# Transformer trunk with attention, state-space layer and mixture-of-experts for 256 tokens

A Trainium2 kernel in raw Bass, and a series of changes to it. Each change is traced through the code, then its result is given.

The kernel runs attention, a dense feed-forward layer, a state-space layer and a routed expert layer over 256 tokens, with activations held channel by channel in SBUF. The sync engine streams weight pieces into a 14-piece `ring`; in the expert part it loads entries of two pieces' width into seven ring slots and two slots of `more`, and each slot's semaphore counts its loads in steps of 16. For the experts, PE gathers routed tokens through PSUM, the Scalar engine copies them to `hg`, and the Pool engine moves one block of 32 tokens at a time into `hbuf`. The Pool, PE, Scalar and Vector engines pass each block along by `hbuf_ready`, `gu_done`, `silu_ready`, `e_hid`, `hidT_ready`, `down_done` and `acc_done`, over seven rounds of 512 hidden columns. Cumulative block counts per expert are read at run time from `items`, and the sync engine reuses a slot once `gu_done` or `down_done` shows that its last reader has finished.

## The inputs

The reference program's inputs, by name, type and shape:

~~~text
x: float32 [1, 256, 1024]
c: float32 [1, 1024]
positions: int32 [1, 256]
mod_w: float32 [2, 1024, 6144]
mod_b: float32 [2, 6144]
norm_mix_g: float32 [2, 1024]
norm_ffn_g: float32 [2, 1024]
ev_w_in: float32 [1, 1024, 3072]
ev_conv_w: float32 [1, 3, 512]
ev_w_out: float32 [1, 1024, 1024]
ffn_w_gate: float32 [1, 1024, 2816]
ffn_w_up: float32 [1, 1024, 2816]
ffn_w_down: float32 [1, 2816, 1024]
ssm_a_re: float32 [1, 64, 64]
ssm_a_im: float32 [1, 64, 64]
ssm_log_step: float32 [1, 64]
ssm_b_re: float32 [1, 64, 64, 16]
ssm_b_im: float32 [1, 64, 64, 16]
ssm_c_re: float32 [1, 64, 16, 64]
ssm_c_im: float32 [1, 64, 16, 64]
ssm_d: float32 [1, 1024]
glu_w: float32 [1, 1024, 2048]
glu_b: float32 [1, 2048]
moe_router_w: float32 [1, 1024, 8]
moe_router_b: float32 [1, 8]
moe_w_gate: float32 [1, 8, 1024, 3584]
moe_w_up: float32 [1, 8, 1024, 3584]
moe_w_down: float32 [1, 8, 3584, 1024]
final_norm_g: float32 [1024]
~~~

## The kernel

This version passes the check below. Parts that the changes do not touch are left out, as marked.

~~~python
from contextlib import ExitStack
import numpy as np
import concourse.bass as bass
from concourse import mybir
ALU = mybir.AluOpType
ACT = mybir.ActivationFunctionType
AX = mybir.AxisListType
F32 = mybir.dt.float32
I32 = mybir.dt.int32
P = 128
D = 1024
T = 256
NC = D // P
EPS = 1e-6
HEADS, HEAD = 8, 64
D_FF = 2816
D_FFE = 3584
EXPERTS = 8
FB = 256
FF_UNITS = D_FF // FB
ROUND = 512
ROUNDS = D_FFE // ROUND
BLK = 32
LEAST = 2
SLOT = 128
UPTO = [min(8 * (e + 1), 14 + 2 * e) if e else 8 for e in range(EXPERTS)]
MOST = UPTO[-1]
GATHERS = MOST * BLK // SLOT
GATHERED = [-(-n * BLK // SLOT) for n in UPTO]
GATHER_AT = [range(GATHERED[e - 1] if e else 0, GATHERED[e]) for e in range(EXPERTS)]
GU, DN = 2, 1
STEP = GU + DN
PAIRS = ROUNDS * EXPERTS * STEP
assert T <= 8 * BLK and MOST == 2 * T // BLK + LEAST * (EXPERTS - 2)
GROUPS, GCH, STATES = 64, 16, 64
LB = P // GCH
KB = T // LB
TILES = GROUPS * STATES // P
BATCHES = 4
BT = TILES // BATCHES
RING = 14
PIECE = 2048
W_IN, W_OUT, SSM, GLU = 12, 4, 3 * BATCHES, 8
MORE, MORE_AT = 2, EXPERTS * STEP
MOD_GROUPS = 24
GAP_MODS, ROUTER_MODS = range(19, 22), range(22, MOD_GROUPS)
DENSE = 2 * GAP_MODS.stop + W_IN + W_OUT + 3 * FF_UNITS
PRE = DENSE + SSM + GLU + 2 * len(ROUTER_MODS)
C_ID, C_ROT, C_ONE, C_TRI, C_BIAS, C_IOTA, C_REV, C_INV = 0, 240, 368, 496, 624, 1008, 1136, 1152
C_EPS, C_QUAD = 1153, 1154
C_THR, C_E1, C_E32, C_SID = 1155, 1161, 1169, 1185
C_SEL = 1213
C_ALL = 1341
K_C, K_MODB, K_GAIN, K_CONV, K_D, K_GLUB, K_ARE, K_AIM, K_LS, K_RB, K_RW = 0, 8, 104, 144, 156, 164, 180, 212, 244, 276, 292
K_ALL = 356
MAGIC = 12582912.0
PI_LOW = 3.1415925
def two_pi_parts():
    full = 2 * np.pi
    first = 6.28125
    second = float(np.float32(np.round((full - first) * 2 ** 20) / 2 ** 20))
    return first, second, float(np.float32(full - first - second))
# ... lines 63 to 78 left out
PLAN = side_plan()
USE = {(kind, i, s): use for steps in PLAN.values() for kind, i, s, use in steps}
LATE_AT = {n: i for n, steps in PLAN.items() for kind, i, _, _ in steps if kind == "rows"}
assert list(LATE_AT.values()) == list(range(MOD_GROUPS // 2, GAP_MODS.start))
SIDE_USES = sum(2 if kind == "param" and i != 2 else 1 for steps in PLAN.values() for kind, _, i, _ in steps)
ROW_USES = [use for (kind, _, _), use in USE.items() if kind == "rows"]
def psum_count(use):
    return use + 1 - sum(u < use for u in ROW_USES)
def stream_order():
    def mod(a, b):
        return [("mod", i) for i in range(2 * a, 2 * b)]
    order = mod(0, 4) + [("in", w) for w in range(W_IN)] + mod(4, 10) + [("out", w) for w in range(W_OUT)] + mod(10, 12)
    def side(n):
        return [p for kind, g, _, _ in PLAN.get(n, []) if kind == "rows" for p in mod(g, g + 1)]
    for f in range(FF_UNITS):
        order += [("gate", f)] + side(3 * f) + [("up", f)] + side(3 * f + 1)
        if f:
            order += [("down", f - 1)] + side(3 * f + 2)
    return order + [("down", FF_UNITS - 1)] + mod(GAP_MODS.start, GAP_MODS.stop)
def pair_plan():
    plan, last, queue = [], {}, list(range(RING // 2))
    for n in range(PAIRS):
        if n < RING // 2:
            s = n
        elif MORE_AT <= n < MORE_AT + MORE:
            s = RING // 2 + n - MORE_AT
            queue.append(s)
        else:
            s = queue.pop(0)
            queue.append(s)
        plan.append((s, last.get(s)))
        last[s] = n
    return plan
PAIR_PLAN = pair_plan()
ORDER = stream_order()
AT = {key: n for n, key in enumerate(ORDER)}
assert len(ORDER) == DENSE
def trunk_kernel(nc, xt_in, pos_in, cols_in, consts_in, ssm_in, dense_in, expert_in, ssm_scr, out):
    ctx = ExitStack()
    with ctx:
        def sb(name, cols, dt=F32):
            return ctx.enter_context(nc.sbuf_tensor(name, [P, cols], dt))
        def sem(name):
            return ctx.enter_context(nc.semaphore(name))
        PS = ctx.enter_context(nc.psum_tensor("PS", [P, 8, 512], F32))
        ring = sb("ring", RING * PIECE)
        buf_b = sb("buf_b", NC * T)
        arena = sb("arena", MOST * 256 + MORE * 2 * PIECE + 1612 + MOST * 256)
        buf_a = arena[:, 0:2048]
        buf_h = arena[:, 2048:4096]
# ... lines 129 to 140 left out
        def chunked(b):
            return b.rearrange("p (c t) -> p c t", c=NC)
        A, B, H = chunked(buf_a), chunked(buf_b[:, :]), chunked(buf_h)
        def resid(k):
            return A if k < 2 else B
        def scratch(k):
            return B if k < 2 else A
# ... lines 148 to 154 left out
        def swap16(rows, a, b):
            at = C_SEL + 32 * (2 * a + b)
            return consts[rows, at:at + 32]
        o = 0
        def take(n):
            nonlocal o
            o += n
            assert o <= 10240
            return work[:, o - n:o]
# ... lines 164 to 187 left out
        def take(n):
            nonlocal o
            o += n
            assert o <= 1612
            return extra[:, o - n:o]
# ... lines 193 to 201 left out
        def gain(k):
            return cols[:, K_GAIN + 8 * k:K_GAIN + 8 * k + 8]
        def part(k, which):
            at = 48 * (k // 2) + 24 * (k % 2) + 8 * which
            return modc[:, at:at + 8]
# ... lines 207 to 209 left out
        def row_late(n):
            at = NC * 32 + P * (1 + n % 4)
            return ssm_par[:, at:at + P]
# ... lines 213 to 230 left out
        (y_laid, yd_ready, gelu_ready, sig_ready,) = [sem(n) for n in "y_laid yd_ready gelu_ready sig_ready".split()]
        (logits_turned, logits_taken, logits_ready, htm_psum, htm_ready, picked_ready, gap_ready,) = [sem(n) for n in "logits_turned logits_taken logits_ready htm_psum htm_ready picked_ready gap_ready".split()]
        (pick_exp, pos_ready, items_ready, places_ready, sel_ready,) = [sem(n) for n in "pick_exp pos_ready items_ready places_ready sel_ready".split()]
        (e_gather, hg_ready, spread_ready, spread_psum, reps_ready, more_full0, more_full1) = [sem(n) for n in "e_gather hg_ready spread_ready spread_psum reps_ready more_full0 more_full1".split()]
        (hbuf_ready, gu_done, silu_ready, e_hid, hidT_ready,) = [sem(n) for n in "hbuf_ready gu_done silu_ready e_hid hidT_ready".split()]
        (down_done, acc_done, part_zeroed, gate_part, gt_ready,) = [sem(n) for n in "down_done acc_done part_zeroed gate_part gt_ready".split()]
        (e_scat, e_x, final_ready,) = [sem(n) for n in "e_scat e_x final_ready".split()]
        (out_stored,) = [sem(n) for n in "out_stored".split()]
        def slot(n):
            return ring[:, (n % RING) * PIECE:(n % RING + 1) * PIECE]
        def expert_at(rnd, e):
            return (rnd * EXPERTS + e) * STEP
        def pair_slot(n):
            s = PAIR_PLAN[n][0]
            if s < RING // 2:
                return ring[:, 2 * s * PIECE:(2 * s + 2) * PIECE]
            s -= RING // 2
            return more[:, 2 * s * PIECE:(2 * s + 2) * PIECE]
        def pair_sem(n):
            s = PAIR_PLAN[n][0]
            return ring_full[2 * s] if s < RING // 2 else (more_full0, more_full1)[s - RING // 2]
        def pair_full(n):
            s = PAIR_PLAN[n][0]
            dense_uses = sum(m % RING == 2 * s for m in range(PRE)) if s < RING // 2 else 0
            return pair_sem(n), 16 * (dense_uses + sum(PAIR_PLAN[m][0] == s for m in range(n + 1)))
        def mod_cell(g):
            return PS[:, 6 + g // 4 % 2, g % 4 * P:(g % 4 + 1) * P]
        def gap_cell(n):
            return PS[:, 3, n * P:(n + 1) * P]
        def blocks_upto(eng, experts=range(EXPERTS)):
            return [eng.value_load(items[0:1, e:e + 1], min_val=LEAST * (e + 1), max_val=UPTO[e]) for e in experts]
        block = ctx.enter_context(nc.Block())
        @block.sync
        def _(sp):
            def load(n, src):
                if n >= RING:
                    sp.wait_ge(piece_done, n - RING + 1)
                sp.dma_start(slot(n), src).then_inc(ring_full[n % RING], 16)
            for n in range(DENSE):
                load(n, dense_in[n])
            sp.wait_ge(bt_spilled, 16 * BATCHES)
            sp.wait_ge(ct_spilled, 16 * BATCHES)
            sp.wait_ge(t_spilled, 16 * BATCHES)
            for n in range(SSM):
                load(DENSE + n, ssm_scr[n])
            for n in range(GLU):
                load(DENSE + SSM + n, dense_in[DENSE + n])
            for n in range(2 * len(ROUTER_MODS)):
                load(DENSE + SSM + GLU + n, dense_in[DENSE + GLU + n])
            def load_pair(n):
                sp.dma_start(pair_slot(n), expert_in[n]).then_inc(pair_sem(n), 16)
            for n in range(RING // 2):
                sp.wait_ge(piece_done, 1 + max(m for m in range(PRE) if m % RING in (2 * n, 2 * n + 1)))
                load_pair(n)
            sp.wait_ge(items_ready, 1)
            upto = blocks_upto(sp)
            for n in range(RING // 2, PAIRS):
                prior = PAIR_PLAN[n][1]
                if prior is None:
                    sp.wait_ge(e_gather, GATHERS)
                    sp.wait_ge(spread_psum, 1)
                else:
                    step, k = divmod(prior, STEP)
                    rnd, e = divmod(step, EXPERTS)
                    sp.wait_ge(gu_done if k < GU else down_done, upto[e] + upto[-1] * rnd)
                load_pair(n)
        AT_BT, AT_T, AT_CT = DENSE, DENSE + BATCHES, DENSE + 2 * BATCHES
        AT_GLU = DENSE + SSM
        @block.tensor
        def _(pe):
            used = [0]
            def piece():
                n = used[0]
                pe.wait_ge(ring_full[n % RING], 16 * (n // RING + 1))
                used[0] += 1
                return slot(n)
            def k_chunks(w):
                return w.rearrange("p (c n) -> p c n", c=NC)
            def sums(k, bank):
                for cp in range(4):
                    pe.wait_ge(squares_ready, 4 * k + cp + 1)
                    for c in (2 * cp, 2 * cp + 1):
                        mm = pe.matmul(PS[:, bank, 0:T], ones, scratch(k)[:, c, :], start=(c == 0), stop=(c == NC - 1))
                mm.then_inc(sumsq_ready, 1)
            def mod_rows(g, to, cond=cond32):
                for h in range(2):
# ... lines 317 to 321 left out
                    mm.then_inc(piece_done, 1)
            def spin(n, bank):
                for _ in range(n):
                    pe.matmul(PS[:, bank, 0:T], ident, consts[:, 0:T], start=True, stop=True)
            def dense(bank, moving, chunk_sem=None, chunk_base=0, chunks=1):
                w = k_chunks(piece())
                for j in range(2):
# ... lines 329 to 340 left out
            def rope(s):
                pe.wait_ge(proj_act, s + 1)
                if s >= 2:
                    pe.wait_ge(rope_ready, s - 1)
                src = (qT, kT)[s // 2]
                pe.matmul(PS[:, 3 + s % 2, :], rot, src[:, (s % 2) * 512:(s % 2 + 1) * 512], start=True,
                          stop=True).then_inc(rope_psum, 1)
# ... lines 348 to 418 left out
            def side_bank(u):
                if u >= 2:
                    pe.wait_ge(param_evac, u - 1)
                return 2 + u % 2
# ... lines 423 to 453 left out
            def segment(n):
                for kind, i, s, use in PLAN.get(n, []):
                    if kind == "param":
                        param_step(i, s, use)
                    else:
                        mod_rows(i, PS[:, side_bank(use), 0:P], cond_late)
# ... lines 460 to 519 left out
            def own(q, slot_, i):
                return PS[32 * i:32 * i + 32, 4 + q, slot_ * P:(slot_ + 1) * P]
# ... lines 522 to 565 left out
            M = r[5]
# ... lines 567 to 570 left out
            pe.matmul(PS[:, 2, 16:24], ones, M[:, 8:16], start=False, stop=True).then_inc(pos_ready, 1)
            def gather(g):
                pe.wait_ge(sel_ready, g + 1)
                if g >= 2:
                    pe.wait_ge(hg_ready, g - 1)
                bank = 6 - 2 * (g % 2)
                for c in range(NC):
                    for tt in range(2):
                        mm = pe.matmul(PS[:, bank + c // 4, (c % 4) * SLOT:(c % 4 + 1) * SLOT],
                                       h_tm[:, tt * D + c * P:tt * D + (c + 1) * P],
                                       sel[:, tt * MOST * BLK + g * SLOT:tt * MOST * BLK + (g + 1) * SLOT], start=(tt == 0), stop=(tt == 1))
                mm.then_inc(e_gather, 1)
            def spread_turn():
                pe.wait_ge(spread_ready, 1)
                pe.wait_ge(hg_ready, 4)
                for k in range(8):
                    mm = pe.transpose(PS[:, 4 + k // 4, (k % 4) * P:(k % 4 + 1) * P], spread[:, k * P:(k + 1) * P], ident)
                mm.then_inc(spread_psum, 1)
            def gate_up(at, fresh):
                for c in range(NC):
# ... lines 591 to 593 left out
                    for q in range(4):
                        mm = pe.matmul(PS[32 * q:32 * q + 32, 0, 0:256], hbuf[:, c * BLK:(c + 1) * BLK],
                                       w[:, q * 256:(q + 1) * 256], start=(c == 0), stop=(c == NC - 1))
                mm.then_inc(gu_done, 1)
            def e_down(at):
                for ch in range(4):
                    w = pair_slot(at + GU)[:, ch * D:(ch + 1) * D]
                    for q in range(4):
                        mm = pe.matmul(PS[32 * q:32 * q + 32, 1, 0:256], hidT[:, ch * BLK:(ch + 1) * BLK],
                                       w[:, q * 256:(q + 1) * 256], start=(ch == 0), stop=(ch == 3))
                mm.then_inc(down_done, 1)
            def scatter(first=False, last=False):
                for h in range(2):
                    for q in range(4):
                        rows = slice(BLK * q, BLK * q + BLK)
                        mm = pe.matmul(PS[:, 4 + q, h * T:(h + 1) * T], accb[rows, h * P:(h + 1) * P], gtb[rows, :],
                                       start=(first and h == 0), stop=last, skip_group_check=True)
                mm.then_inc(e_scat, 1)
            spin(3, 3)
            pe.wait_ge(htm_ready, 4)
            gather(0)
            pe.wait_ge(items_ready, 1)
            upto = blocks_upto(pe, range(EXPERTS // 2))
            gather(1)
            upto += blocks_upto(pe, range(EXPERTS // 2, EXPERTS))
            for rnd in range(ROUNDS):
                if rnd == ROUNDS - 1:
                    pe.wait_ge(part_zeroed, 1)
                    pe.wait_ge(reps_ready, 1)
                    scatter(first=True)
                for e in range(EXPERTS):
                    at = expert_at(rnd, e)
                    if rnd == 0 and e:
                        for g in GATHER_AT[e]:
                            gather(g)
                        if e == 3:
                            spread_turn()
                    if rnd == 0 and e == 0:
                        pe.wait_ge(hbuf_ready, 1)
                        gate_up(at, True)
                    else:
                        first = upto[-1] * rnd + upto[e - 1] if e else upto[-1] * rnd
                        pe.wait_ge(hbuf_ready, first + 1)
                        pe.wait_ge(e_hid, first)
                        gate_up(at, True)
                        pe.wait_ge(hidT_ready, first)
                        pe.wait_ge(acc_done, first)
                        e_down(at - STEP)
                        if e and rnd == ROUNDS - 1:
                            pe.wait_ge(gt_ready, upto[e - 1])
                            scatter()
                    pe.wait_ge(*pair_full(at + GU))
                    with pe.Fori(upto[e - 1] + 1 if e else 1, upto[e]) as j:
                        pe.wait_ge(hbuf_ready, j + upto[-1] * rnd + 1)
                        pe.wait_ge(e_hid, j + upto[-1] * rnd)
                        gate_up(at, False)
                        pe.wait_ge(hidT_ready, j + upto[-1] * rnd)
                        pe.wait_ge(acc_done, j + upto[-1] * rnd)
                        e_down(at)
                        if rnd == ROUNDS - 1:
                            pe.wait_ge(gt_ready, j)
                            scatter()
            pe.wait_ge(hidT_ready, upto[-1] * ROUNDS)
            pe.wait_ge(acc_done, upto[-1] * ROUNDS)
            e_down(expert_at(ROUNDS - 1, EXPERTS - 1))
            pe.wait_ge(gt_ready, upto[-1])
            scatter()
            pe.wait_ge(gt_ready, upto[-1] + 1)
            pe.wait_ge(acc_done, upto[-1] * ROUNDS + 1)
            scatter(last=True)
            spin(3, 2)
            sums(4, 0)
        @block.scalar
        def _(act):
            steps = [0]
            def copy(out_ap, in_ap):
                return act.activation(out_ap, in_ap, ACT.Copy)
            act.dma_start(cols[:, :], cols_in).then_inc(cols_loaded, 16)
            act.dma_start(consts[:, :], consts_in).then_inc(tables_loaded, 16)
            act.dma_start(buf_a, xt_in).then_inc(x_loaded, 16)
            act.wait_ge(cols_loaded, 16)
            act.activation(att_st[:, 0:8], cols[:, K_C:K_C + 8], ACT.Exp, scale=-1.0).then_inc(cond_exp, 1)
            act.activation(s_cols[0], cols[:, K_LS:K_LS + 32], ACT.Exp).then_inc(dt_ready, 1)
            def squares(k, wait):
                for cp in range(4):
                    wait(cp)
                    act.activation(scratch(k)[:, 2 * cp:2 * cp + 2, :], resid(k)[:, 2 * cp:2 * cp + 2, :],
                                   ACT.Square).then_inc(squares_ready, 1)
            def root(k, bank):
                act.wait_ge(sumsq_ready, k + 1)
                act.activation(stat[:, :], PS[:, bank, 0:T], ACT.Sqrt, scale=1.0 / D,
                               bias=consts[:, C_EPS:C_EPS + 1]).then_inc(rms_ready, 1)
            def shift(k, chunks=range(NC)):
                for c in chunks:
                    act.wait_ge(norm_ready, NC * k + c + 1)
                    act.activation(H[:, c, :], scratch(k)[:, c, :], ACT.Identity, bias=part(k, 0)[:, c:c + 1]).then_inc(h_ready, 1)
            def x_wait(k):
                return lambda cp: act.wait_ge(x_updated, 8 * (k - 1) + 2 * (cp + 1))
            act.wait_ge(x_loaded, 16)
            squares(0, lambda cp: None)
# ... lines 694 to 727 left out
            for h in range(HEADS):
# ... lines 729 to 733 left out
                copy(ptb[:, (h % 2) * 384:(h % 2 + 1) * 384], PS[:, (5, 0)[h % 2], 0:384]).then_inc(pt_ready, 1)
            squares(1, x_wait(1))
            root(1, 2)
            shift(1)
            def param_take(u, out_ap, n, view=None):
                act.wait_ge(param_psum, psum_count(u))
                src = PS[:, 2 + u % 2, 0:n]
                copy(out_ap, src if view is None else view(src)).then_inc(param_evac, 1)
            def param_step(q, s, use):
                if s in (0, 1):
# ... lines 744 to 766 left out
            for f in range(FF_UNITS):
                act.wait_ge(piece_done, AT["gate", f] + 1)
                if f:
                    act.wait_ge(hid_ready, f)
                act.activation(f_act, PS[:, 0, :], ACT.Silu).then_inc(gate_act, 1)
                for n in (3 * f, 3 * f + 1, 3 * f + 2) + ((3 * FF_UNITS,) if f == FF_UNITS - 1 else ()):
                    for kind, i, s, use in PLAN.get(n, []):
                        if kind == "param":
                            param_step(i, s, use)
                        else:
# ... lines 777 to 779 left out
                            copy(row_late(i), PS[:, 2 + use % 2, 0:P]).then_inc(param_evac, 1)
            squares(2, x_wait(2))
            root(2, 0)
            shift(2)
# ... lines 784 to 786 left out
            for q in range(BATCHES):
                act.wait_ge(piece_done, AT_BT + q + 1)
                for ri in range(2):
                    for g in range(2):
                        rows = slice(64 * g, 64 * g + 64)
                        copy(vbuf[rows, ri * 1024 + q * 256:ri * 1024 + (q + 1) * 256].rearrange("p (t k) -> p t k", t=BT),
                             PS[rows, 2 * (q % 2) + ri, :].rearrange("p (t g k) -> p t g k", t=BT, g=2)[:, :, g, :]
                             ).then_inc(v_ready, 1)
            for cp in range(4):
                act.wait_ge(yd_ready, 2 * (cp + 1))
                act.activation(gT[:, 2 * cp:2 * cp + 2, :], A[:, 2 * cp:2 * cp + 2, :], ACT.Gelu_apprx_tanh).then_inc(gelu_ready, 1)
            for i in range(4):
                act.wait_ge(piece_done, AT_GLU + 2 * i + 2)
                if i >= 2:
                    act.wait_ge(x_updated, 16 + 2 * (i - 1))
                for j in range(2):
                    at = (i % 2) * 512 + j * T
                    a = act.activation(sig[:, at:at + T], PS[:, 6 + i % 2, j * T:(j + 1) * T], ACT.Sigmoid,
                                       bias=cols[:, K_GLUB + 8 + 2 * i + j:K_GLUB + 9 + 2 * i + j])
                a.then_inc(sig_ready, 1)
            squares(3, x_wait(3))
            root(3, 0)
            shift(3)
            for n, m in enumerate(range(4)):
                act.wait_ge(htm_psum, n + 1)
                copy(h_tm[:, m * 512:(m + 1) * 512], PS[:, (6, 7, 0, 1)[m], :]).then_inc(htm_ready, 1)
            act.wait_ge(gap_ready, 1)
            act.activation(r2[5], r2[4], ACT.Exp).then_inc(pick_exp, 1)
            act.activation(e_act_b[:, 0:2], r2[4], ACT.Silu)
            def take_gathered(g):
                act.wait_ge(e_gather, g + 1)
                bank = 6 - 2 * (g % 2)
                copy(hg[:, g * 1024:(g + 1) * 1024].rearrange("p (j c r) -> p c j r", j=4, c=NC),
                     PS[:, bank:bank + 2, :].rearrange("p b (c j r) -> p (b c) j r", c=4, j=4)).then_inc(hg_ready, 1)
            def silu():
                return act.activation(e_act_b, PS[:, 0, 0:SLOT], ACT.Silu)
            act.wait_ge(items_ready, 1)
            upto = blocks_upto(act)
            take_gathered(0)
            take_gathered(1)
            for e in range(EXPERTS):
                for g in GATHER_AT[e] if e else ():
                    take_gathered(g)
                if e == 3:
                    act.wait_ge(spread_psum, 1)
                    copy(reps, PS[:, 4:6, :].rearrange("p b n -> p (b n)")).then_inc(reps_ready, 1)
                if e == 0:
                    act.wait_ge(gu_done, 1)
                    silu().then_inc(silu_ready, 1)
                with act.Fori(upto[e - 1] if e else 1, upto[e]) as j:
                    act.wait_ge(gu_done, j + 1)
                    silu().then_inc(silu_ready, 1)
            for rnd in range(1, ROUNDS):
                with act.Fori(0, upto[-1]) as j:
                    act.wait_ge(gu_done, j + upto[-1] * rnd + 1)
                    silu().then_inc(silu_ready, 1)
            squares(4, lambda cp: act.wait_ge(e_x, cp + 1))
            root(4, 0)
            for cp in range(4):
                at = slice(2 * cp * T, 2 * (cp + 1) * T)
                act.wait_ge(final_ready, 2 * (cp + 1))
                act.dma_start(out[:, at], buf_h[:, at]).then_inc(out_stored, 16)
            act.wait_ge(out_stored, 16 * 4)
        @block.vector
        def _(dve):
            steps = [0]
            def link(ins):
                steps[0] += 1
                ins.then_inc(dve_step, 1)
                dve.wait_ge(dve_step, steps[0])
            def tt(o_, a, b, op):
                return dve.tensor_tensor(o_, a, b, op)
            def cmul(o_re, o_im, a_re, a_im, b_re_, b_im_, tmp):
                tt(o_re, a_re, b_re_, ALU.mult)
                link(tt(tmp, a_im, b_im_, ALU.mult))
                link(tt(o_re, o_re, tmp, ALU.subtract))
                tt(o_im, a_re, b_im_, ALU.mult)
                link(tt(tmp, a_im, b_re_, ALU.mult))
                link(tt(o_im, o_im, tmp, ALU.add))
# ... lines 866 to 874 left out
            def inv_rms(k):
                dve.wait_ge(rms_ready, k + 1)
                link(dve.reciprocal(stat[:, :], stat[:, :]))
            def gains(k):
                a = acol[:, 8 * k:8 * k + 8]
                link(dve.tensor_scalar(a, part(k, 1), 1.0, None, ALU.add))
                link(tt(a, a, gain(k), ALU.mult))
            def scaled(k):
                for c in range(NC):
                    dve.scalar_tensor_tensor(scratch(k)[:, c, :], resid(k)[:, c, :], acol[:, 8 * k + c:8 * k + c + 1], stat[:, :],
                                             ALU.mult, ALU.mult).then_inc(norm_ready, 1)
            def mod_add(to, n, turned):
                return tt(modc[:, to:to + n], turned[:, 0:32 * n:32], mod_bT[:, to:to + n], ALU.add)
            def mod_take(first, last, turned):
                dve.wait_ge(piece_done, AT["mod", 2 * last + 1] + 1)
                g = first
# ... lines 891 to 895 left out
                link(s)
                mod_add(4 * first, 4 * (last + 1 - first), turned).then_inc(mod_taken, 1)
            def gap_take(groups, pieces, turned):
                dve.wait_ge(piece_done, pieces)
                link(dve.transpose(turned, PS[:, 3, 0:len(groups) * P]))
                mod_add(4 * groups.start, 4 * len(groups), turned).then_inc(mod_taken, 1)
            def mod_late(g):
                dve.wait_ge(param_evac, USE["rows", g, 0] + 1)
                if g > MOD_GROUPS // 2:
                    dve.wait_ge(late_turned, 2 * (g - MOD_GROUPS // 2))
                dve.transpose(mod_turned, row_late(g)).then_inc(late_turned, 1)
                dve.wait_ge(late_turned, 2 * (g - MOD_GROUPS // 2) + 1)
                mod_add(4 * g, 4, mod_turned).then_inc(late_turned, 1)
# ... lines 909 to 943 left out
            def tmp3(n):
                return sco[:, 0:TILES * n].rearrange("p (t n) -> p t n", n=n)
            def wide(a, n):
                return a.unsqueeze(2).broadcast_to([P, TILES, n])
# ... lines 948 to 990 left out
            def mask(h):
# ... lines 992 to 999 left out
                link(dve.tensor_reduce(mx[:, 1:2], s[:, 128:384], AX.X, ALU.max))
                dve.tensor_scalar(att_st[:, 16 + 2 * h:18 + 2 * h], mx, -0.125, None, ALU.mult).then_inc(negmax_ready, 1)
            def scale(h):
                dve.wait_ge(exp_ready, h + 1)
# ... lines 1004 to 1006 left out
                dve.tensor_scalar(s[:, 0:128], s[:, 0:128], l[:, 0:1], None, ALU.mult)
                dve.tensor_scalar(s[:, 128:384], s[:, 128:384], l[:, 1:2], None, ALU.mult).then_inc(probs_ready, 1)
            def head_pair(j):
                dve.wait_ge(pv_ready, 2 * j + 2)
                dve.tensor_copy(H[:, j, :], PS[:, 1 + j % 2, 0:T]).then_inc(attn_out, 1)
# ... lines 1012 to 1031 left out
            def residual(k, ch, src):
                return dve.scalar_tensor_tensor(resid(k)[:, ch, :], src, part(k, 2)[:, ch:ch + 1], resid(k)[:, ch, :],
                                                ALU.mult, ALU.add)
# ... lines 1035 to 1050 left out
                def v4(a):
                    return a.rearrange("p (t b c) -> p t b c", t=BT, b=LB)
# ... lines 1053 to 1079 left out
                def blocked(a):
                    return a.rearrange("p (k b) -> p b k", b=LB)
# ... lines 1082 to 1103 left out
            for q in range(BATCHES):
                at, ts = slice(q * 256, (q + 1) * 256), slice(BT * q, BT * (q + 1))
                def both(a):
                    return a[:, at].unsqueeze(1).broadcast_to([P, 2, 256])
                v = vbuf.rearrange("p (r n) -> p r n", r=2)[:, :, at]
# ... lines 1109 to 1142 left out
            def v2(a):
                return a.rearrange("p (t e) -> p t e", e=EXPERTS)
            def wide2(a):
                return a.unsqueeze(2).broadcast_to([P, 2, EXPERTS])
            logit, eq, first, rest, second, M, place = r
            def best(src, onehot, mx, at):
                link(dve.tensor_reduce(mx, v2(src), AX.X, ALU.max))
                link(tt(v2(eq), v2(src), wide2(mx), ALU.is_equal))
                link(tt(eq, eq, rev, ALU.mult))
                link(dve.tensor_reduce(at, v2(eq), AX.X, ALU.max))
                link(tt(v2(onehot), v2(rev), wide2(at), ALU.is_equal))
# ... lines 1154 to 1159 left out
            best(rest, second, r2[2], r2[3])
            tt(M, first, second, ALU.add).then_inc(picked_ready, 1)
            tt(r2[4], r2[2], r2[0], ALU.subtract).then_inc(gap_ready, 1)
            dve.wait_ge(pos_ready, 1)
            few, run, ahead = nbs
# ... lines 1165 to 1168 left out
            link(dve.tensor_tensor_scan(run, ones[:, 0:8], few, 0.0, ALU.mult, ALU.add))
            tt(items[:, 0:EXPERTS], run, consts[:, C_E1:C_E1 + 8], ALU.add).then_inc(items_ready, 1)
            link(tt(ahead, run, few, ALU.subtract))
            dve.wait_ge(picked_ready, 1)
# ... lines 1173 to 1200 left out
            def col(a, at):
                return a[:, bass.ds(at, 1)]
            def wide_block(a, j):
                return a[:, bass.ds(j * 256, 256)]
            def gate_hid():
                return tt(e_hid_b, e_act_b, PS[:, 0, SLOT:2 * SLOT], ALU.mult)
            def turn_hid():
                return dve.transpose(hidT, e_hid_b)
            def keep(dst, rnd):
                if rnd == 0:
                    return dve.tensor_copy(dst, PS[:, 1, 0:256])
                return tt(dst, dst, PS[:, 1, 0:256], ALU.add)
            def gate_rows(j):
                sid = col(consts, j + C_SID)
                dve.scalar_tensor_tensor(gtb, reps[:, 0:256], sid, reps[:, 512:768], ALU.is_equal, ALU.mult)
                dve.scalar_tensor_tensor(gtmp, reps[:, 256:512], sid, reps[:, 768:1024], ALU.is_equal, ALU.mult).then_inc(gate_part, 1)
                dve.wait_ge(gate_part, j + 1)
                tt(gtb, gtb, gtmp, ALU.add).then_inc(gt_ready, 1)
            def keep_last(j):
                tt(accb, wide_block(acc, j), PS[:, 1, 0:256], ALU.add).then_inc(acc_done, 1)
            dve.wait_ge(items_ready, 1)
            blocks = dve.value_load(items[0:1, EXPERTS - 1:EXPERTS], min_val=LEAST * EXPERTS, max_val=MOST)
            for rnd in range(ROUNDS):
                dve.wait_ge(silu_ready, blocks * rnd + 1 if rnd else 1)
                if rnd:
                    dve.wait_ge(hidT_ready, blocks * rnd)
# ... lines 1227 to 1230 left out
                else:
                    dve.nop().then_inc(acc_done, 1)
                dve.wait_ge(e_hid, blocks * rnd + 1 if rnd else 1)
                turn_hid().then_inc(hidT_ready, 1)
                if rnd == ROUNDS - 1:
# ... lines 1236 to 1238 left out
                with dve.Fori(1, blocks) as j:
# ... lines 1240 to 1247 left out
                    if rnd == ROUNDS - 1:
# ... lines 1249 to 1251 left out
                        gate_rows(j - 1)
            dve.wait_ge(down_done, blocks * ROUNDS)
            dve.wait_ge(e_scat, blocks + 1)
            keep_last(blocks - 1)
# ... lines 1256 to 1259 left out
            for q in range(4):
                for h in range(2):
                    s = residual(3, 2 * q + h, PS[:, 4 + q, h * T:(h + 1) * T])
                s.then_inc(e_x, 1)
            inv_rms(4)
            for c in range(NC):
# ... lines 1266 to 1268 left out
        def _(pool):
            steps = [0]
            def link(ins):
                steps[0] += 1
                ins.then_inc(pool_step, 1)
                pool.wait_ge(pool_step, steps[0])
            def tt(o_, a, b, op):
                return pool.tensor_tensor(o_, a, b, op)
# ... lines 1277 to 1289 left out
            for q in range(BATCHES):
# ... lines 1291 to 1308 left out
                tt(out4[:, 1], cr, pi, ALU.mult)
                link(tt(tmp, ci, pr, ALU.mult))
                link(tt(out4[:, 1], out4[:, 1], tmp, ALU.add))
                pool.tensor_scalar(out4[:, 1], out4[:, 1], -1.0, None, ALU.mult).then_inc(ct_ready, 1)
            pool.wait_ge(h_ready, 3 * NC)
            pool.wait_ge(t_spilled, 16 * BATCHES)
            pool.memset(xs[:, :, :, 0:1], 0.0).then_inc(xz_zeroed, 1)
            pool.wait_ge(xs_ready, 2 * BATCHES)
            pool.wait_ge(piece_done, AT_GLU)
            for g in range(GATHERS):
                s = pool.tensor_scalar(places[:, g * SLOT:(g + 1) * SLOT], iota, float(SLOT * g), None, ALU.add)
            s.then_inc(places_ready, 1)
            def load_block(j):
                return pool.tensor_copy(hbuf, hg[:, bass.ds(j * 256, 256)])
            pool.wait_ge(items_ready, 1)
            upto = blocks_upto(pool)
            pool.wait_ge(hg_ready, 1)
            pool.tensor_copy(hbuf, hg[:, 0:256]).then_inc(hbuf_ready, 1)
            for e in range(EXPERTS):
                pool.wait_ge(hg_ready, GATHERED[e])
                with pool.Fori(upto[e - 1] if e else 1, upto[e]) as j:
                    pool.wait_ge(gu_done, j)
                    load_block(j).then_inc(hbuf_ready, 1)
            pool.wait_ge(e_gather, GATHERS)
            pool.wait_ge(spread_psum, 1)
            pool.memset(accb, 0.0)
            pool.memset(gtb, 0.0).then_inc(part_zeroed, 1)
            for rnd in range(1, ROUNDS):
                with pool.Fori(0, upto[-1]) as j:
                    pool.wait_ge(gu_done, j + upto[-1] * rnd)
                    load_block(j).then_inc(hbuf_ready, 1)
def shape_constants():
    t = np.zeros((P, C_ALL), np.float32)
    t[:, C_ID:C_ID + P] = np.eye(P)
    rope = HEAD // 4
    for m in range(P):
        d = m % HEAD
        if d < rope // 2:
            t[m + rope // 2, C_ROT + m] = -1.0
        elif d < rope:
            t[m - rope // 2, C_ROT + m] = 1.0
        if d < rope:
            t[m, C_INV] = np.float32(500000.0) ** np.float32(-2.0 * (d % (rope // 2)) / rope)
    t[:, C_ONE:C_ONE + P] = 1.0
    t[:, C_TRI:C_TRI + P] = np.triu(np.ones((P, P)), 1)
    dist = np.arange(T)[:, None] - np.arange(T)[None, :]
    many = sum(((dist >= 0) & (dist <= w) & (dist % dil == 0)).astype(int) for w, dil in ((128, 1), (512, 4), (2048, 16)))
    bias = np.where(many > 0, 8.0 * np.log(np.maximum(many, 1)), -1e30)
    t[:, C_BIAS:C_BIAS + 128] = bias[:128, :128]
    t[:, C_BIAS + 128:C_BIAS + 384] = bias[128:, :]
    t[:, C_IOTA:C_IOTA + P] = np.arange(P)
    t[:, C_REV:C_REV + 16] = np.tile(8 - np.arange(8), 2)
    t[:, C_EPS] = EPS
    for a in range(2):
        for b in range(2):
            for r in range(P):
                if r // 16 % 2 == a:
                    t[r, C_SEL + 32 * (2 * a + b) + 16 * b + r % 16] = 1.0
    t[::32, C_QUAD] = 1.0
    t[:, C_THR:C_THR + 6] = BLK * np.arange(LEAST, 8)
    t[:, C_E1:C_E1 + 8] = LEAST * (1 + np.arange(8))
    t[:, C_E32:C_E32 + 16] = np.tile(LEAST * BLK * np.arange(8), 2)
    t[:, C_SID:C_SID + MOST] = BLK * np.arange(MOST)[None, :] + np.arange(P)[:, None] % BLK
    return t
def kernel(x, c, positions, mod_w, mod_b, norm_mix_g, norm_ffn_g, ev_w_in, ev_conv_w, ev_w_out, ffn_w_gate, ffn_w_up,
# ... lines 1374 to 1377 left out
    def columns(a):
        return np.asarray(a).reshape(-1, P).T
    def rows_in(w):
        w = np.asarray(w)
        return w.reshape(NC, P, w.shape[1] // FB, FB).transpose(2, 1, 0, 3).reshape(-1, P, PIECE)
    def rows_down(w):
        w = np.asarray(w)
        return w.reshape(w.shape[0] // FB, 2, P, D).transpose(0, 2, 1, 3).reshape(-1, P, PIECE)
    def states(a):
        a = np.asarray(a)[np.arange(GROUPS).reshape(2, 4, 4, 2).transpose(0, 3, 1, 2).ravel()]
        a = a.reshape((TILES, P) + a.shape[2:])
        return np.moveaxis(a, 0, 1).reshape(P, -1)
    by = {
        "mod": np.asarray(mod_w).reshape(2, 2, 4, P, MOD_GROUPS // 2, 4, 4, 32).transpose(0, 4, 1, 3, 2, 6, 5, 7).reshape(-1, P, PIECE),
        "in": rows_in(np.asarray(ev_w_in)[0])[[0, 1, 2, 3, 4, 5, 8, 9, 10, 11, 6, 7]],
        "out": rows_in(np.asarray(ev_w_out)[0]), "gate": rows_in(np.asarray(ffn_w_gate)[0]),
        "up": rows_in(np.asarray(ffn_w_up)[0]), "down": rows_down(np.asarray(ffn_w_down)[0]),
    }
    glu = rows_in(np.asarray(glu_w)[0])[[0, 4, 1, 5, 2, 6, 3, 7]]
    dense_stream = np.concatenate([by[k][i:i + 1] for k, i in ORDER] + [glu, by["mod"][2 * ROUTER_MODS.start:]])
    w_g, w_u, w_d = [np.asarray(a)[0] for a in (moe_w_gate, moe_w_up, moe_w_down)]
    def quarters(w):
        return w.reshape(EXPERTS, NC, P, ROUNDS, 4, P).transpose(3, 0, 2, 1, 4, 5)
    first = np.stack([quarters(w_g), quarters(w_u)], axis=5).reshape(ROUNDS, EXPERTS, P, GU, 2 * PIECE).transpose(0, 1, 3, 2, 4)
    last = w_d.reshape(EXPERTS, ROUNDS, 4, 4, BLK, D).transpose(1, 0, 2, 4, 3, 5)
    last = last.reshape(ROUNDS, EXPERTS, P, DN, 2 * PIECE).transpose(0, 1, 3, 2, 4)
    expert_stream = np.concatenate([first, last], axis=2).reshape(-1, P, 2 * PIECE)
    mix_g, ffn_g = np.asarray(norm_mix_g), np.asarray(norm_ffn_g)
    small = np.concatenate([
        columns(c), columns(mod_b), columns(mix_g[0]), columns(ffn_g[0]), columns(mix_g[1]), columns(ffn_g[1]),
        columns(final_norm_g), columns(np.asarray(ev_conv_w)[0]), columns(ssm_d), columns(glu_b),
        states(np.asarray(ssm_a_re)[0]), states(np.asarray(ssm_a_im)[0]),
        states(np.repeat(np.asarray(ssm_log_step)[0][:, None], STATES, 1)),
        np.broadcast_to(np.tile(np.asarray(moe_router_b)[0], 2), (P, 16)),
        np.asarray(moe_router_w)[0].reshape(NC, P, EXPERTS).transpose(1, 0, 2).reshape(P, -1)], axis=1)
    ssm_small = np.concatenate([states(np.asarray(ssm_b_re)[0]), states(np.asarray(ssm_b_im)[0]),
                                states(np.asarray(ssm_c_re)[0].transpose(0, 2, 1)),
                                states(np.asarray(ssm_c_im)[0].transpose(0, 2, 1))], axis=1)
    arrays = {
        "xt": np.asarray(x)[0].T.reshape(NC, P, T).transpose(1, 0, 2).reshape(P, -1),
        "positions": np.asarray(positions), "small": small, "consts": shape_constants(), "ssm_small": ssm_small,
        "dense_stream": dense_stream, "expert_stream": expert_stream,
    }
    arrays = {"in_" + n: np.ascontiguousarray(a) for n, a in arrays.items()}
    nc = bacc.Bacc("TRN2", target_bir_lowering=False, num_devices=1, dynamic_dma_scratch_size=1024)
    args = [nc.dram_tensor(n, a.shape, mybir.dt.from_np(a.dtype), kind="ExternalInput").ap() for n, a in arrays.items()]
    ssm_scr = nc.dram_tensor("ssm_scratch", (SSM, P, PIECE), F32, kind="Internal").ap()
    out = nc.dram_tensor("out_t", (P, NC * T), F32, kind="ExternalOutput").ap()
# ... lines 1426 to 1429 left out
~~~

## The check

Each version is built for the chip and then run in the instruction-level simulator with its race detector on. The run must end, and the outputs must be finite and agree with the reference within bounds. A version can fail by a data race (a PSUM bank conflict among them), a semaphore race, a deadlock, NaN or inf, wrong values, a read of memory that it has not written, or a refusal by the build. The simulator fills memory that was never written with NaN and refuses most reads of bytes that still belong to an earlier tile.

## Change 1, to the kernel above

~~~diff
--- before.py
+++ after.py
@@ -609,13 +609,11 @@
                         mm = pe.matmul(PS[:, 4 + q, h * T:(h + 1) * T], accb[rows, h * P:(h + 1) * P], gtb[rows, :],
                                        start=(first and h == 0), stop=last, skip_group_check=True)
                 mm.then_inc(e_scat, 1)
-            spin(3, 3)
             pe.wait_ge(htm_ready, 4)
             gather(0)
+            gather(1)
             pe.wait_ge(items_ready, 1)
-            upto = blocks_upto(pe, range(EXPERTS // 2))
-            gather(1)
-            upto += blocks_upto(pe, range(EXPERTS // 2, EXPERTS))
+            upto = blocks_upto(pe)
             for rnd in range(ROUNDS):
                 if rnd == ROUNDS - 1:
                     pe.wait_ge(part_zeroed, 1)
@@ -661,7 +659,6 @@
             pe.wait_ge(gt_ready, upto[-1] + 1)
             pe.wait_ge(acc_done, upto[-1] * ROUNDS + 1)
             scatter(last=True)
-            spin(3, 2)
             sums(4, 0)
         @block.scalar
         def _(act):
@@ -807,7 +804,7 @@
             squares(3, x_wait(3))
             root(3, 0)
             shift(3)
-            for n, m in enumerate(range(4)):
+            for n, m in enumerate((0, 2, 1, 3)):
                 act.wait_ge(htm_psum, n + 1)
                 copy(h_tm[:, m * 512:(m + 1) * 512], PS[:, (6, 7, 0, 1)[m], :]).then_inc(htm_ready, 1)
             act.wait_ge(gap_ready, 1)
~~~

The change drops two groups of filler matmuls, issues `gather(1)` before PE's `items_ready` wait, reads all block counts at once, and reorders the Scalar engine's copies into `h_tm`. Two things are to be checked: whether each `htm_psum` count awaited covers the PSUM bank then copied, and whether banks 4 and 5 are free of earlier readers and writers when `gather(1)` writes them.

The new loop takes `m` through 0, 2, 1, 3, while the wait stays `act.wait_ge(htm_psum, n + 1)` and the bank stays `(6, 7, 0, 1)[m]`. The kernel above pairs count 1 with bank 6, 2 with bank 7, 3 with bank 0 and 4 with bank 1, one count for each bank of 512 columns. At `n` = 1 the new loop awaits 2 and reads bank 0. Count 2 covers banks 6 and 7; bank 0 belongs to the third count, so PE can still be writing it. Nothing else orders that write and the Scalar engine's read, and the Trainium skill's PSUM page makes two engines in one bank and quadrant a collision.

`gather(1)` computes bank 6 - 2 = 4 and writes banks 4 and 5. It stands behind `pe.wait_ge(htm_ready, 4)`, and the four copies that raise `htm_ready` follow `squares(3, x_wait(3))`, which awaits `x_updated` up to 24, the last residual update of the state-space layer, so that layer's use of these banks is over. `blocks_upto(pe)` still follows `items_ready`. The break is the read of bank 0.

Verdict: it fails with a data race.

Result: the version failed with a data race.

~~~text
PsumBankConflict: PSUM bank conflict (core 0): Activation READ(PS) and the earlier PE WRITE(PS) both use PSUM bank 0, partitions 0-31, and nothing orders them: the earlier instruction is PE instruction #2274 and engine Activation is only synchronized with PE instructions through #2270. Two engines may not access one 2048-byte PSUM bank within the same 32-partition quadrant at the same time, reads included and whether or not their bytes overlap (here partitions 0-127 on PE and 0-127 on Activation): the bank is one single-ported RAM per partition and the hardware does not arbitrate. On trn2 the NEFF runs to completion and NRT reports TRAINIUM_NC_ERROR_TYPE_PSUM_COLLISION (NRT_EXEC_COMPLETED_WITH_ERR, code 1004), a colliding read can return corrupted data and a colliding Activation or DVE write is mostly dropped; measured for every pairing of a PE write, an Activation read or write and a DVE read or write in one block, clean across quadrants and across banks. Order the two with a semaphore wait, or put them on different banks. (neuron-cc's scheduler fences such pairs, in a pass concourse does not run; Tile serializes the accesses to each PSUM bank.)
[cut]
~~~

## Change 2, to the kernel above

~~~diff
--- before.py
+++ after.py
@@ -109,7 +109,11 @@
         plan.append((s, last.get(s)))
         last[s] = n
     return plan
+def joined_pairs():
+    firsts = range(0, ROUNDS * EXPERTS * STEP, STEP)
+    return [n for n in firsts if PAIR_PLAN[n + 1][0] == PAIR_PLAN[n][0] + 1 != RING // 2]
 PAIR_PLAN = pair_plan()
+JOINED = joined_pairs()
 ORDER = stream_order()
 AT = {key: n for n, key in enumerate(ORDER)}
 assert len(ORDER) == DENSE
@@ -240,19 +244,20 @@
             return ring[:, (n % RING) * PIECE:(n % RING + 1) * PIECE]
         def expert_at(rnd, e):
             return (rnd * EXPERTS + e) * STEP
-        def pair_slot(n):
+        def pair_slot(n, pairs=1):
             s = PAIR_PLAN[n][0]
             if s < RING // 2:
-                return ring[:, 2 * s * PIECE:(2 * s + 2) * PIECE]
+                return ring[:, 2 * s * PIECE:2 * (s + pairs) * PIECE]
             s -= RING // 2
-            return more[:, 2 * s * PIECE:(2 * s + 2) * PIECE]
+            return more[:, 2 * s * PIECE:2 * (s + pairs) * PIECE]
         def pair_sem(n):
             s = PAIR_PLAN[n][0]
             return ring_full[2 * s] if s < RING // 2 else (more_full0, more_full1)[s - RING // 2]
         def pair_full(n):
+            n = n - 1 if n - 1 in JOINED else n
             s = PAIR_PLAN[n][0]
             dense_uses = sum(m % RING == 2 * s for m in range(PRE)) if s < RING // 2 else 0
-            return pair_sem(n), 16 * (dense_uses + sum(PAIR_PLAN[m][0] == s for m in range(n + 1)))
+            return pair_sem(n), 16 * (dense_uses + sum(PAIR_PLAN[m][0] == s and m - 1 not in JOINED for m in range(n + 1)))
         def mod_cell(g):
             return PS[:, 6 + g // 4 % 2, g % 4 * P:(g % 4 + 1) * P]
         def gap_cell(n):
@@ -1402,6 +1407,8 @@
     last = w_d.reshape(EXPERTS, ROUNDS, 4, 4, BLK, D).transpose(1, 0, 2, 4, 3, 5)
     last = last.reshape(ROUNDS, EXPERTS, P, DN, 2 * PIECE).transpose(0, 1, 3, 2, 4)
     expert_stream = np.concatenate([first, last], axis=2).reshape(-1, P, 2 * PIECE)
+    for n in JOINED:
+        expert_stream[n:n + 2] = expert_stream[n:n + 2].transpose(1, 0, 2).reshape(2, P, 2 * PIECE)
     mix_g, ffn_g = np.asarray(norm_mix_g), np.asarray(norm_ffn_g)
     small = np.concatenate([
         columns(c), columns(mod_b), columns(mix_g[0]), columns(ffn_g[0]), columns(mix_g[1]), columns(ffn_g[1]),
~~~

The change adds `JOINED`, regroups `expert_stream` for joined pairs, and makes `pair_full` use the first pair's semaphore and leave second pairs out of its counts. Two things are to be checked: whether each `pair_full` wait is met only once the pair's own `load_pair` transfer has landed, and whether the layout of `expert_stream` matches what `load_pair` reads for the entries in `JOINED`.

`load_pair` still issues one transfer per entry, each with `.then_inc(pair_sem(n), 16)`. Entry 0 raises `ring_full[0]` and entry 1 raises `ring_full[2]`. `PRE` is 117, so pieces 0 and 2 of the ring each have 9 dense uses, or 144; the two expert loads raise each semaphore to 160. Entry 0 is in `JOINED`, so `pair_full(1)` now returns `ring_full[0]` and 16 * (9 + 1) = 160. That is entry 0's transfer. On `ring_full[2]` PE has waited only for 144, in `piece()`. The two transfers share a queue, but entry 1's is issued after entry 0's, so the completion of entry 0's transfer does not show that entry 1's data has landed. `gate_up` can read slot 1 while entry 1 is still being written there.

The layout is a second fault. After regrouping, row q of entry 0 is old row q // 2 of entry q % 2, yet `expert_in[n]` is copied row for row into one slot, so landed weights would also be wrong. The unordered read of `ring` is met first, because outputs are compared only after the run.

Verdict: it fails with a data race.

Result: the version failed with a data race.

~~~text
RaceCondition: Single-core race (core 0)
READ(ring) without proper synchronization with prior op WRITE(ring) that updates ring_full2 to 160, but this READ only waited on ring_full2 >= 144. The prior op is SDMA packets on HWDGE queue of SP (qSPDynamicHW) engines 0,1,2,3,4,5,6,7,8,9,10,11,12,13,14,15 (#118 on engine 0).
Prior Instruction I-278 :  SP DMACopy wait:S[piece_done]>=116 out=[dt.float32@ring_set+4096:[[28672, 128], [1, 4096]]] in=[dt.float32@in_expert_stream_set+524288:[[4096, 128], [1, 4096]]] queue=qSPDynamicHW mode=Copy oob_is_err=True cce_op=AluOpType.bypass single_packet=False ant_dge_precooked=True  update:S[ring_full2]+=16
[cut]
~~~

## Change 3, to the kernel above

~~~diff
--- before.py
+++ after.py
@@ -109,7 +109,11 @@
         plan.append((s, last.get(s)))
         last[s] = n
     return plan
+def joined_pairs():
+    firsts = range(0, ROUNDS * EXPERTS * STEP, STEP)
+    return [n for n in firsts if PAIR_PLAN[n + 1][0] == PAIR_PLAN[n][0] + 1 != RING // 2]
 PAIR_PLAN = pair_plan()
+JOINED = joined_pairs()
 ORDER = stream_order()
 AT = {key: n for n, key in enumerate(ORDER)}
 assert len(ORDER) == DENSE
@@ -240,19 +244,20 @@
             return ring[:, (n % RING) * PIECE:(n % RING + 1) * PIECE]
         def expert_at(rnd, e):
             return (rnd * EXPERTS + e) * STEP
-        def pair_slot(n):
+        def pair_slot(n, pairs=1):
             s = PAIR_PLAN[n][0]
             if s < RING // 2:
-                return ring[:, 2 * s * PIECE:(2 * s + 2) * PIECE]
+                return ring[:, 2 * s * PIECE:2 * (s + pairs) * PIECE]
             s -= RING // 2
-            return more[:, 2 * s * PIECE:(2 * s + 2) * PIECE]
+            return more[:, 2 * s * PIECE:2 * (s + pairs) * PIECE]
         def pair_sem(n):
             s = PAIR_PLAN[n][0]
             return ring_full[2 * s] if s < RING // 2 else (more_full0, more_full1)[s - RING // 2]
         def pair_full(n):
+            n = n - 1 if n - 1 in JOINED else n
             s = PAIR_PLAN[n][0]
             dense_uses = sum(m % RING == 2 * s for m in range(PRE)) if s < RING // 2 else 0
-            return pair_sem(n), 16 * (dense_uses + sum(PAIR_PLAN[m][0] == s for m in range(n + 1)))
+            return pair_sem(n), 16 * (dense_uses + sum(PAIR_PLAN[m][0] == s and m - 1 not in JOINED for m in range(n + 1)))
         def mod_cell(g):
             return PS[:, 6 + g // 4 % 2, g % 4 * P:(g % 4 + 1) * P]
         def gap_cell(n):
@@ -278,7 +283,12 @@
             for n in range(2 * len(ROUTER_MODS)):
                 load(DENSE + SSM + GLU + n, dense_in[DENSE + GLU + n])
             def load_pair(n):
-                sp.dma_start(pair_slot(n), expert_in[n]).then_inc(pair_sem(n), 16)
+                if n - 1 in JOINED:
+                    first = pair_slot(n - 1, 2)
+                    both = expert_in[n - 1:n + 1].rearrange("k p w -> (k p w)").rearrange("(p w) -> p w", p=P)
+                    sp.dma_start(first, both).then_inc(pair_sem(n - 1), 16)
+                elif n not in JOINED:
+                    sp.dma_start(pair_slot(n), expert_in[n]).then_inc(pair_sem(n), 16)
             for n in range(RING // 2):
                 sp.wait_ge(piece_done, 1 + max(m for m in range(PRE) if m % RING in (2 * n, 2 * n + 1)))
                 load_pair(n)
@@ -1402,6 +1412,8 @@
     last = w_d.reshape(EXPERTS, ROUNDS, 4, 4, BLK, D).transpose(1, 0, 2, 4, 3, 5)
     last = last.reshape(ROUNDS, EXPERTS, P, DN, 2 * PIECE).transpose(0, 1, 3, 2, 4)
     expert_stream = np.concatenate([first, last], axis=2).reshape(-1, P, 2 * PIECE)
+    for n in JOINED:
+        expert_stream[n:n + 2] = expert_stream[n:n + 2].transpose(1, 0, 2).reshape(2, P, 2 * PIECE)
     mix_g, ffn_g = np.asarray(norm_mix_g), np.asarray(norm_ffn_g)
     small = np.concatenate([
         columns(c), columns(mod_b), columns(mix_g[0]), columns(ffn_g[0]), columns(mix_g[1]), columns(ffn_g[1]),
~~~

The change loads each pair of entries listed in `JOINED` with one DMA into two adjacent slots, with `expert_stream` regrouped and `pair_full` recounted to suit. Two things are to be checked: whether `pair_full` names the semaphore and count that `load_pair` produces for every pair, and whether the view `both` delivers each partition's two rows to the slots that `gate_up` reads.

For a first entry in `JOINED`, `load_pair` issues nothing; for its second it issues one transfer with `.then_inc(pair_sem(n - 1), 16)`. `pair_full` maps a second entry to `n - 1`, and its sum skips every `m` with `m - 1` in `JOINED`, which is exactly the set of loads that add nothing to their own slot's semaphore. Entries 0 and 1 both await `ring_full[0]` at 16 * (9 + 1) = 160, raised by the joint transfer. Entry 8, a single load into slot 1, awaits `ring_full[2]` at 160: 144 from dense pieces plus its own 16. The sync engine passes the reuse waits of both entries before the transfer, since the first one's wait comes an iteration earlier. A first entry `n` is now also held until the second slot is free; where that slot is reused, its last reader is a `gate_up` at least two expert steps back, which needs no entry from `n` on, so no circle arises.

`both` flattens (2, 128, 4096) and cuts it into 128 rows of 8192. Row p is flat rows 2p and 2p + 1, which the regrouping filled with partition p of the first and second entry. `pair_slot(n - 1, 2)` spans slots s and s + 1, and `!= RING // 2` keeps a span from leaving `ring`. Each slot gets its own entry's rows.

Verdict: it passes the check.

Result: the version passed the check.

## Change 4, to the kernel above

~~~diff
--- before.py
+++ after.py
@@ -812,7 +812,6 @@
                 copy(h_tm[:, m * 512:(m + 1) * 512], PS[:, (6, 7, 0, 1)[m], :]).then_inc(htm_ready, 1)
             act.wait_ge(gap_ready, 1)
             act.activation(r2[5], r2[4], ACT.Exp).then_inc(pick_exp, 1)
-            act.activation(e_act_b[:, 0:2], r2[4], ACT.Silu)
             def take_gathered(g):
                 act.wait_ge(e_gather, g + 1)
                 bank = 6 - 2 * (g % 2)
@@ -820,10 +819,10 @@
                      PS[:, bank:bank + 2, :].rearrange("p b (c j r) -> p (b c) j r", c=4, j=4)).then_inc(hg_ready, 1)
             def silu():
                 return act.activation(e_act_b, PS[:, 0, 0:SLOT], ACT.Silu)
+            take_gathered(0)
+            take_gathered(1)
             act.wait_ge(items_ready, 1)
             upto = blocks_upto(act)
-            take_gathered(0)
-            take_gathered(1)
             for e in range(EXPERTS):
                 for g in GATHER_AT[e] if e else ():
                     take_gathered(g)
@@ -840,7 +839,8 @@
                 with act.Fori(0, upto[-1]) as j:
                     act.wait_ge(gu_done, j + upto[-1] * rnd + 1)
                     silu().then_inc(silu_ready, 1)
-            squares(4, lambda cp: act.wait_ge(e_x, cp + 1))
+            act.wait_ge(e_x, 4)
+            squares(4, lambda cp: None)
             root(4, 0)
             for cp in range(4):
                 at = slice(2 * cp * T, 2 * (cp + 1) * T)
~~~

The change removes a two-column Silu, moves the first two `take_gathered` calls ahead of the Scalar engine's `items_ready` wait, and replaces the stepwise `e_x` waits by one. Two things are to be checked: whether `hg` may be written once only `e_gather` has been awaited, and whether `e_x` reaching 4 covers every chunk that `squares(4)` reads.

`take_gathered(0)` awaits `e_gather` 1, from the last matmul of `gather(0)`, which stands behind `htm_ready` 4 and its `sel_ready` wait. The Trainium skill's TensorE page says that matmuls complete in program order, so PE's earlier reads are over. The Scalar engine itself has passed `shift(3)`, which awaits `norm_ready` up to 32, the end of the Vector engine's `scaled(3)`. A routed token's column in `sel` depends on `ahead`, which the Vector engine computes after it has issued the `items_ready` increment, so the old wait added no order that `sel_ready` does not give. `take_gathered(1)` awaits `e_gather` 2, and PE issues `gather(1)` after its own `items_ready` wait. The Scalar engine's `items_ready` wait serves `blocks_upto(act)`, which still follows it. Neither gather awaits `hg_ready`, because `g` is below 2, so no circle arises, and `hg` may be written.

The Vector engine raises `e_x` once per `q`, on the second of the chunks 2q and 2q + 1, and its queue is strict FIFO. Four counts cover all eight chunks of `resid(4)`, which is `B`, and no `e_x` increment depends on `squares(4)`. The removed Silu wrote two columns of `e_act_b`, which `silu()` overwrites over all 128 columns before raising `silu_ready`.

Verdict: it passes the check.

Result: the version passed the check.

## Change 5, on top of change 3

~~~diff
--- before.py
+++ after.py
@@ -254,10 +254,9 @@
             s = PAIR_PLAN[n][0]
             return ring_full[2 * s] if s < RING // 2 else (more_full0, more_full1)[s - RING // 2]
         def pair_full(n):
-            n = n - 1 if n - 1 in JOINED else n
             s = PAIR_PLAN[n][0]
             dense_uses = sum(m % RING == 2 * s for m in range(PRE)) if s < RING // 2 else 0
-            return pair_sem(n), 16 * (dense_uses + sum(PAIR_PLAN[m][0] == s and m - 1 not in JOINED for m in range(n + 1)))
+            return pair_sem(n), 16 * (dense_uses + sum(PAIR_PLAN[m][0] == s for m in range(n + 1)))
         def mod_cell(g):
             return PS[:, 6 + g // 4 % 2, g % 4 * P:(g % 4 + 1) * P]
         def gap_cell(n):
~~~

The change restores the older `pair_full`, in which every pair waits on its own slot's semaphore and every earlier use of that slot is counted, while the joined loads stay. Two things are to be checked: whether the increments issued by `load_pair` reach every count that `pair_full` returns, and whether a met wait implies that the pair's own data has landed in its slot.

For entry 1 the restored `pair_full` returns `ring_full[2]` and 16 * (9 + 1) = 160: piece 2 of the ring has 9 dense uses among the 117 of `PRE`, and entry 1 counts as one more. Entries 0 and 1 are joined, so `load_pair(1)` does `.then_inc(pair_sem(n - 1), 16)`, which raises `ring_full[0]`. `ring_full[2]` stays at 144. The next load that raises it is entry 8, a single load into slot 1, and the sync engine must first issue entry 7.

Entry 7 reuses slot 0, whose prior entry is 0, so the sync engine waits for `gu_done` to reach `upto[0]`, which is 2 or more. `gu_done` is raised at the end of `gate_up`, and PE's first `gate_up` needs entry 1, whose wait stands at 144 of 160. PE waits for the sync engine and the sync engine for PE; the Scalar engine waits behind them for `gu_done` 1 and the Vector engine for `silu_ready` 1. As to the second place, the count 160 on `ring_full[2]` would stand for entry 8's data, not entry 1's, but it is never reached.

Verdict: it deadlocks.

Result: the version deadlocked.

~~~text
DeadlockException: Deadlock detected!
simulate(): machine quiescent with 42 timeline(s) still parked — deadlock:
  core 0 I-11013: parked on SemWait { wait: SyncWait { sync_type: semaphore, id: 195, ant_name: Some("gu_done"), wait_mode: sem_ge_imm, wait_value: Some(1), wait_reg: None }, receive_overhead_ns: 8 }
  core 0 I-11015: parked on DeviceAcquire { device: Engine { engine: Activation, component: WAIT_STAGE }, role: OTHER, parts: DeviceParts { mask: 65535, mode: 0 } }
  core 0 I-12074: parked on SemWait { wait: SyncWait { sync_type: semaphore, id: 196, ant_name: Some("silu_ready"), wait_mode: sem_ge_imm, wait_value: Some(1), wait_reg: None }, receive_overhead_ns: 7 }
  core 0 I-12075: parked on DeviceAcquire { device: Engine { engine: DVE, component: WAIT_STAGE }, role: OTHER, parts: DeviceParts { mask: 65535, mode: 0 } }
[cut]
~~~
